# A change to a kernel

A Trainium2 kernel in raw Bass. Each change is traced through the code before it is run; then its result is given, and at the end why.

## The inputs

From the reference program:

~~~python
D_MODEL = 1024
BATCH = 1
SEQ = 1024
DEPTH = 1
GRID_W = 64
CTX_LEN = 256
HEAD_DIM = 64
A_HEADS = 8
A_KV_HEADS = 2
A_WINDOW = 128
A_BLOCK = 128
B_HEADS = 8
NA_MAX_KH = 8
NA_KW = 16
NA_ROW_BLOCK = 2
A_WIDTH = A_HEADS * HEAD_DIM
A_KV_WIDTH = A_KV_HEADS * HEAD_DIM
B_WIDTH = B_HEADS * HEAD_DIM
MIX_WIDTH = A_WIDTH + B_WIDTH
IN_COLS = A_WIDTH + 2 * A_KV_WIDTH + 3 * B_WIDTH
FFN_HIDDEN = -(-8 * D_MODEL // (3 * 256)) * 256
N_MOD = 6
ROPE_BASE = 10000.0
EPS = 1e-6
CHUNK = 64
D_MIX = D_MODEL
D_A = D_MIX // 2
D_B = D_MIX - D_A
A_HEADS_2 = 4
A_HEAD_DIM = D_A // A_HEADS_2
B_HEADS_2 = 4
B_DK = D_B // 2
B_DV = D_B
B_HEAD_K = B_DK // B_HEADS_2
B_HEAD_V = B_DV // B_HEADS_2
B_GATE_RANK = 16
B_GATE_TAU = 16.0
D_FF = 4 * D_MODEL
D_IN = 2 * D_A + 2 * B_DK + 2 * B_DV + B_GATE_RANK
_drawn_inputs = setup_inputs
def setup_inputs(seed=0):
    out = dict(first_inputs(seed))
    for name, value in second_inputs(seed + 1).items():
        if name != "x":
            out[name + "_2"] = value
    return out
def setup_inputs(seed=0):
    import zlib
    import numpy as np
    out = dict(_drawn_inputs(seed))
    spreads = {}
    factors = {'norm1_g': 4.218,
     'qn_a': 8.0,
     'kn_a': 8.0,
     'sink_a': 8.0,
     'qn_b': 8.0,
     'kn_b': 8.0,
     'rpb_b': 8.0,
     'on_a': 3.521,
     'on_b': 3.519,
     'norm2_g': 2.826,
     'gmlp_ln_g_2': 19.262,
     'gmlp_ln_b_2': 45.446,
     'gla_out_g_2': 10.122,
     'gmlp_bs_2': 8.0,
     'gmlp_out_g_2': 6.361,
     'post_mix_g_2': 2.957,
     'pre_ff_g_2': 2.773,
     'post_ff_g_2': 3.1}
    for name, (base, spread) in spreads.items():
        noise = np.random.default_rng([zlib.crc32(name.encode()), seed]).standard_normal(out[name].shape)
        drawn = base * np.exp(spread * noise) if base else spread * noise
        out[name] = __import__('jax').numpy.asarray(drawn.astype(out[name].dtype))
    for name, factor in factors.items():
        out[name] = (out[name] * factor).astype(out[name].dtype)
    return out
~~~

## The kernel

This version passes the check below. Parts that the changes do not touch are left out, as marked.

~~~python
from contextlib import ExitStack
import numpy as np
import concourse.bass as bass
from concourse import mybir
F32 = mybir.dt.float32
F32R = mybir.dt.float32r
ALU = mybir.AluOpType
ACT = mybir.ActivationFunctionType
AX_X = mybir.AxisListType.X
ds = bass.ds
P = 128
D = 1024
S = 1024
CTX = 256
NT = S // P
# ... lines 16 to 38 left out
def program(nc, t, out):
# ... lines 40 to 129 left out
    with ctx:
# ... lines 131 to 218 left out
        def norm_tile(pool, j, before, width, groups=1):
# ... lines 220 to 245 left out
        def turn_tile(pe, j, b, before, bank0=4, step=2):
# ... lines 247 to 255 left out
        def turned_hi(act, j, b, before, bank0=4, at=0, step=2):
# ... lines 257 to 259 left out
        def turned_lo(dve, j, b, before, bank0=4, at=0, step=2):
            dve.wait_ge(th_done, before + j + 1)
            dve.tensor_tensor(tile_cols(ht_lo, j + at), turned(b, bank0, step), tile_cols(ht_hi, j + at).bitcast(F32), ALU.subtract).then_inc(tl_done, 1)
        def norms_pool(pool, n, before, width, groups=1, shift=None, shifts=0):
# ... lines 264 to 274 left out
        def turn_act(act, n, before, used, at=0):
# ... lines 276 to 280 left out
        def turn_dve(dve, n, before, source, gain, shifted=False, at=0):
# ... lines 282 to 377 left out
        def heads_dve(dve, panel, before, p_next, tiles, t0, d0, sq0, n, mods=None):
# ... lines 379 to 1070 left out
        def seven(tag, n, kinds, w_up, w_down, rows_at, t_at, act_at, s_at, side_at, tiny_at, first=None):
# ... lines 1072 to 1147 left out
            def root_row(pool, j):
                pool.wait_ge(f.sq, f0.sq + j + 1)
                pool.tensor_scalar(sq_ms[:, j:j + 1], sq_sum[:, j:j + 1], 1.0 / D, EPS, ALU.mult, ALU.add).then_inc(f.ms, 1)
                pool.wait_ge(f.ms, f0.ms + j + 1)
                pool.tensor_tensor(sq_rs[:, j:j + 1], sq_ms[:, j:j + 1], neg_half[:, 0:1], ALU.pow).then_inc(f.rs, 1)
# ... lines 1153 to 1222 left out
            def weight_sum(dve, q, i):
                a11, a12, a21, a22 = w_block(q, 0, 0), w_block(q, 1, 0), w_block(q, 0, 1), w_block(q, 1, 1)
                if i == 0:
                    dve.wait_ge(f.w_in[q % 2], f0.w_in[q % 2] + 16 * (q // 2 + 1))
                    if q:
                        dve.wait_ge(f.w_lo, f0.w_lo + 7 * (q - 1) + 4)
                    out, x, y, op = w_s1[:, :, :], a21, a22, ALU.add
                elif i == 1:
                    dve.wait_ge(f.w_sum, f0.w_sum + 4 * q + 1)
                    out, x, y, op = w_s2[:, :, :], w_s1[:, :, :], a11, ALU.subtract
                elif i == 2:
                    dve.wait_ge(f.w_sum, f0.w_sum + 4 * q + 1)
                    out, x, y, op = a21, a11, a21, ALU.subtract
                else:
                    dve.wait_ge(f.w_sum, f0.w_sum + 4 * q + 2)
                    dve.wait_ge(f.w_lo, f0.w_lo + 7 * q + 2)
                    out, x, y, op = a12, a12, w_s2[:, :, :], ALU.subtract
                dve.tensor_tensor(out, x, y, op).then_inc(f.w_sum, 1)
# ... lines 1241 to 1348 left out
            def tick_dve(dve, q, b):
                for i in {P2: (0,), P6: (1,), P5: (2,), P7: (3, 4), P3: (5,), P4: (6,)}.get(b, ()):
                    join(dve, q, i)
                if q + 1 < Q:
                    weight_lo(dve, q + 1, b)
                    if b in (P1, P2, P6, P5):
                        weight_sum(dve, q + 1, {P1: 0, P2: 1, P6: 2, P5: 3}[b])
# ... lines 1356 to 1535 left out
            f.square_row, f.root_row = square_row, root_row
            f.turn_row, f.turn_block, f.row_hi, f.row_lo, f.block_hi, f.block_lo = turn_row, turn_block, row_hi, row_lo, block_hi, block_lo
            f.mix_first, f.mix_second, f.mix_third = mix_first, mix_second, mix_third
            f.load, f.weight_hi, f.weight_lo, f.weight_sum, f.product = load, weight_hi, weight_lo, weight_sum, product
# ... lines 1540 to 1597 left out
        f1 = seven("swiglu", CH1, "gu", ("w_gate", "w_up"), "w_down", k_off, (nat, nat + 16384, k_off + 32768),
                   (k_off + 8192, k_off), k_off + 16384, units(ht, 14, 24, 26, 28, 30), head_gain_at)
        def first_weights_act(act, f, before, behind):
            act.wait_ge(dense_done, before)
            for b in (P1, P2, P6, P5):
                f.weight_hi(act, 0, b)
        def first_weights_dve(dve, f):
            for i in range(3):
                f.weight_sum(dve, 0, i)
            f.weight_lo(dve, 0, P1)
            f.weight_lo(dve, 0, P2)
            f.weight_sum(dve, 0, 3)
            f.weight_lo(dve, 0, P6)
            f.weight_lo(dve, 0, P5)
        OUT_COL = [0, 1, 2, 3, 1, 0]
        OUT_PART = [(0, 0), (1, 0), (2, 0), (3, 0), (2, 4), (3, 4), (4, 4), (5, 4)]
        OUT_STAGE = [out_raw, stage, stage_x, stage, stage, stage_x]
        OUT_LANDED = {1: weights_landed(P_O + 1), 2: (w_landed_2, 64), 3: weights_landed(P_O + 3), 4: weights_landed(P_O + 4),
                      5: (w_landed_2, 80)}
        OUT_FREE = {3: D_O + 8, 4: D_O + 20, 5: D_O + 24}
        OUT_END = D_O + 32
        def out_w(x):
            return (out_hi0[:, :], out_lo0[:, :]) if x == 0 else (w_hi[:, x % 2, :], w_lo[:, x % 2, :])
        def out_load(sp, x):
            sp.dma_start(OUT_STAGE[x][:, :].rearrange("p (k n) -> p k n", k=KT),
                         panel_of(t["w_out"], OUT_COL[x] * PN)).then_inc(OUT_LANDED[x][0], 16)
        def out_split_hi(act, x):
            act.wait_ge(*OUT_LANDED[x])
            if x in OUT_FREE:
                act.wait_ge(dense_done, OUT_FREE[x])
            act.activation(out_w(x)[0], OUT_STAGE[x][:, :], ACT.Copy).then_inc(w_hi_done, 1)
        def out_split_lo(dve, x):
            dve.wait_ge(w_hi_done, P_O + x + 1)
            dve.tensor_tensor(out_w(x)[1], OUT_STAGE[x][:, :], out_w(x)[0].bitcast(F32), ALU.subtract).then_inc(w_lo_done, 1)
        def out_bank(h, i):
            return ps[:, 4 + i if h < 2 else i, 0:PN]
        def out_tile(pe, h, i):
            x, first = OUT_PART[h]
            if i == 0:
                pe.wait_ge(w_lo_done, P_O + x + 1)
            if h == 2:
                pe.wait_ge(tl_done, T_O + NT)
            else:
                pe.wait_ge(tl_done, T_O + first + i + 1)
                pe.wait_ge(dense_evac, D_O + 4 * h + i + 1 - 4)
            wh, wl = (w.rearrange("p (k n) -> p k n", k=KT) for w in out_w(x))
            for k in range(KT):
                a, b = (s[:, k, (first + i) * P:(first + i + 1) * P] for s in (ht_hi, ht_lo))
                pe.matmul(out_bank(h, i), a, wh[:, k, :], start=(k == 0), stop=False)
                pe.matmul(out_bank(h, i), a, wl[:, k, :], start=False, stop=False)
                mm = pe.matmul(out_bank(h, i), b, wh[:, k, :], start=False, stop=(k == KT - 1))
            mm.then_inc(dense_done, 1)
        def merge_sp(sp):
            def x_row(j):
                sp.wait_ge(xn_done, T_O + j + 1)
                sp.dma_start(q_nat[:, j, :], t["x"][0, j * P:(j + 1) * P, :]).then_inc(x_in[j], 16)
            def x1_row(j):
                sp.wait_ge(merged, (12 if j < 4 else 24) + j + 1)
                sp.dma_start(x1_dram[j * P:(j + 1) * P, :], q_nat[:, j, :]).then_inc(x1_stored, 16)
            sp.dma_start(mod_2[:, 0, :], mod_dram[0].partition_broadcast(P)).then_inc(g1_in, 16)
            out_load(sp, 1)
            for j in range(4):
                x_row(j)
            out_load(sp, 2)
            sp.wait_ge(w_lo_done, P_O + 2)
            out_load(sp, 3)
            for j in range(1, 3):
                sp.dma_start(mod_2[:, j, :], mod_dram[j].partition_broadcast(P)).then_inc(mod2_in, 16)
            sp.wait_ge(tr_done, T_O + NT)
            sp.dma_start(norm2[:, :], t["norm2_g"][0].partition_broadcast(P)).then_inc(norm2_in, 16)
            for j in range(4, NT):
                x_row(j)
            sp.wait_ge(w_lo_done, P_O + 4)
            out_load(sp, 5)
            out_load(sp, 4)
            for j in range(4):
                x1_row(j)
            sp.wait_ge(w_lo_done, P_O + 5)
            f1.load(sp, 0)
            sp.wait_ge(w_lo_done, P_O + 6)
            f1.load(sp, 1)
            for j in range(4, NT):
# ... lines 1680 to 1686 stand in the diff
        def merge_pe(pe):
            for h in range(8):
                for i in range(4):
                    out_tile(pe, h, i)
                    if (h, i) in OUT_TURN:
                        out_turn(pe, OUT_TURN[h, i])
                    if (h, i) in OUT_ROW:
                        f1.turn_row(pe, OUT_ROW[h, i])
            blocks_pe(pe, f1, OUT_END)
        def merge_act(act):
            def square(j):
                act.wait_ge(merged, (12 if j < 4 else 24) + j + 1)
                f1.square_row(act, j, q_nat[:, j, :])
            def row(j):
                act.wait_ge(dense_done, D_O + 16)
                f1.row_hi(act, j)
            out_hi(act, 1)
            sum_b(act, NT - 1)
            out_hi(act, 2)
            out_split_hi(act, 1)
            out_hi(act, 3)
            out_hi(act, 4)
            out_hi(act, 5)
            out_split_hi(act, 2)
            out_hi(act, 6)
            out_hi(act, 7)
            out_split_hi(act, 3)
            for j in range(4):
                square(j)
            row(0)
            out_split_hi(act, 4)
            row(1)
            row(2)
            out_split_hi(act, 5)
            row(3)
            act.wait_ge(dense_done, D_O + 28)
            for b in (P1, P2, P6, P5):
                f1.weight_hi(act, 0, b)
                if b == P2:
                    square(4)
            for j in range(5, NT):
                square(j)
            act.wait_ge(dense_done, OUT_END)
            act.wait_ge(x1_stored, 16 * NT)
            blocks_act(act, f1)
        def merge_dve(dve):
            def merge(h, i):
                x, first = OUT_PART[h]
                n, j = 4 * h + i, first + i
                cols = slice(OUT_COL[x] * PN, (OUT_COL[x] + 1) * PN)
                dve.wait_ge(dense_done, D_O + n + 1)
                if n == 0:
                    dve.wait_ge(g1_in, 16)
                if n >= 2:
                    dve.wait_ge(merged, n - 1)
                dve.tensor_tensor(tmp[:, n % 2, :], out_bank(h, i), mod_2[:, 0, cols], ALU.mult).then_inc(dense_evac, 1)
                dve.wait_ge(dense_evac, D_O + n + 1)
                if h in (0, 4):
                    dve.wait_ge(x_in[j], 32)
                dve.tensor_tensor(q_nat[:, j, cols], q_nat[:, j, cols], tmp[:, n % 2, :], ALU.add).then_inc(merged, 1)
            def modulate(k):
                if k == 0:
                    dve.wait_ge(gain2_done, 1)
                    dve.wait_ge(tr_done, T_O + NT)
                    dve.wait_ge(dense_done, D_O + 4)
                dve.wait_ge(f1.rs, k + 1)
                dve.wait_ge(merged, (12 if k < 4 else 24) + k + 1)
                dve.scalar_tensor_tensor(out=f1.row(k), in0=q_nat[:, k, :], scalar=f1.roots[:, k:k + 1], in1=mod_2[:, 2, :],
                                         op0=ALU.mult, op1=ALU.mult).then_inc(f1.scaled, 1)
                dve.wait_ge(f1.scaled, k + 1)
                dve.tensor_tensor(f1.row(k), f1.row(k), mod_2[:, 1, :], ALU.add).then_inc(f1.rows, 1)
            out_scale(dve, 2)
            out_lo(dve, 1)
            merge(0, 0)
            out_scale(dve, 3)
            out_lo(dve, 2)
            merge(0, 1)
            out_split_lo(dve, 1)
            out_scale(dve, 4)
            out_lo(dve, 3)
            merge(0, 2)
            out_scale(dve, 5)
            out_lo(dve, 4)
            merge(0, 3)
            out_scale(dve, 6)
            out_lo(dve, 5)
            merge(1, 0)
            out_scale(dve, 7)
            out_lo(dve, 6)
            merge(1, 1)
            out_split_lo(dve, 2)
            out_lo(dve, 7)
            merge(1, 2)
            merge(1, 3)
            out_split_lo(dve, 3)
            dve.wait_ge(mod2_in, 32)
            dve.wait_ge(norm2_in, 16)
            dve.scalar_tensor_tensor(out=mod_2[:, 2, :], in0=mod_2[:, 2, :], scalar=1.0, in1=norm2[:, :],
                                     op0=ALU.add, op1=ALU.mult).then_inc(gain2_done, 1)
            for h in (2, 3):
                for i in range(4):
                    merge(h, i)
            for i in range(3):
                modulate(i)
                merge(4, i)
            f1.row_lo(dve, 0)
            merge(4, 3)
            modulate(3)
            merge(5, 0)
            out_split_lo(dve, 4)
            merge(5, 1)
            f1.row_lo(dve, 1)
# ... lines 1799 to 1806 stand in the diff
            f1.row_lo(dve, 3)
            merge(6, 2)
            merge(6, 3)
            merge(7, 0)
            f1.weight_lo(dve, 0, P1)
# ... lines 1812 to 1818 stand in the diff
            modulate(5)
            f1.mix_first(dve, 0)
            merge(7, 3)
            modulate(6)
            f1.mix_first(dve, 1)
            modulate(7)
            f1.mix_first(dve, 2)
            f1.mix_first(dve, 3)
            blocks_dve(dve, f1)
        x2_dram = nc.dram_tensor("x2_dram", [S, D], F32, kind="Internal").ap()
        g2 = at("g2", [D], F32, k_off + 2048 * 16)
        gain_z = at("gain_z", [D], F32, k_off + 2048 * 18)
        x1_part = [at(f"x1_part{i}", [512], F32, x) for i, x in enumerate([rope_at, rope_at + 2048, hsq_at] + units(k_off, 15, 11, 12, 13, 14))]
        x1_in = [sem(f"x1_in{i}") for i in range(8)]
        g2_in, x2_step, x2_done, x2_last = sem("g2_in"), sem("x2_step"), sem("x2_done"), sem("x2_last")
        z0_raw = at("z0_raw", [2048], F32, k_off)
        z0_hi = at("z0_hi", [2048], F32R, k_off + 8192)
        z0_lo = at("z0_lo", [2048], F32R, k_off + 2048 * 20)
        N1 = CH1
        def x2_part(m):
            j, h = m % 4 + (4 if m // 4 in (1, 2) else 0), 1 if m < 8 else 0
            return j, h, f1.y[:, j, 512 * h:512 * (h + 1)]
        def load_x1(sp, m):
            j, h, _ = x2_part(m)
            if m >= 8:
                sp.wait_ge(x2_done, m - 7)
            sp.dma_start(x1_part[m % 8][:, :], x1_dram[j * P:(j + 1) * P, 512 * h:512 * (h + 1)]).then_inc(x1_in[m % 8], 16)
        def x2_ready(eng, j):
            if j < 4:
                eng.wait_ge(x2_done, 11 + j + 1)
            else:
                eng.wait_ge(x2_last, 2 * (j - 4) + 2)
        def swiglu_sp(sp):
            f1.up_sp(sp)
            def beside(sp, s):
                if s == N1 + 1:
                    sp.dma_start(g2[:, :], mod_dram[3].partition_broadcast(P)).then_inc(g2_in, 16)
                    sp.dma_start(gain_z[:, :], t["pre_mix_g_2"][0].partition_broadcast(P)).then_inc(gz_in, 16)
                if s == 2 * N1 + 4:
                    load_weights(sp, P_Z, panel_of(t["w_in_2"], Z_FROM[0] * PN), z0_raw[:, :].rearrange("p (k n) -> p k n", k=KT))
                for first, at_step in ((0, 3 * N1 + 3), (4, 3 * N1 + 6), (8, 5 * N1 + 2), (12, 6 * N1 + 1)):
                    if s == at_step:
                        for m in range(first, first + 4):
                            load_x1(sp, m)
            f1.down_sp(sp, beside)
        def swiglu_pool(pool):
            for j in range(NT):
                norm_tile(pool, j, T_Z, D)
        def swiglu_pe(pe):
            f1.down_pe(pe)
            pe.wait_ge(f1.y_add, 24)
            for j in range(4):
                turn_tile(pe, j, j % 2, T_Z, 0)
                f1.tail_pe(pe, j)
            pe.wait_ge(x2_last, 1)
            for j in rows_pe(pe, P_Z, 0, NT, T_Z, D_Z, bank_of=upper_bank, weights=(z0_hi, z0_lo)):
                if j < 4:
                    turn_tile(pe, j + 4, j % 2, T_Z, 0)
                if j < 3:
                    pe.wait_ge(x2_last, 2 * (j + 1) + 1)
        def swiglu_act(act):
            def beside(act, s):
                if s == 3 * N1 + 4:
                    act.wait_ge(*weights_landed(P_Z))
                    act.activation(z0_hi[:, :], z0_raw[:, :], ACT.Copy).then_inc(w_hi_done, 1)
                if 6 * N1 + 4 <= s < 6 * N1 + 8:
                    summed(s - 6 * N1 - 4)
                if s == 6 * N1 + 8:
                    turned_hi(act, 0, 0, T_Z, 0)
            def summed(j):
                x2_ready(act, j)
                sum_tile(act, j, T_Z, f1.y[:, j, :])
            f1.down_act(act, beside)
            for j in range(1, NT):
                turned_hi(act, j, j % 2, T_Z, 0)
                if j < 5:
                    summed(j + 3)
        def swiglu_dve(dve):
            def finish(m):
                j, h, part = x2_part(m)
# ... lines 1899 to 2379 left out
        def leave_pool(pool):
            for j in range(NT + 2):
# ... lines 2382 to 2386 left out
                if j >= 2:
                    f2.root_row(pool, j - 2)
# ... lines 2389 to 2625 left out
~~~

## The check

Each version is built for the chip and then run in the instruction-level simulator with its race detector on. The run must end, and the outputs must be finite and agree with the reference within bounds. A version can fail by a data race, a semaphore race, a deadlock, NaN or inf, wrong values, a read of memory that it has not written, or a refusal by the build. The simulator fills memory that was never written with NaN and refuses most reads of bytes that still belong to an earlier tile. The race detector takes semaphore waits and drains, with what follows from them, as order. Queue order serves between TensorE's matmuls and transposes, except in the row-tile case below; on another engine it does not order a compute instruction's write after an earlier compute instruction's read, whatever the distance. It also counts as data races, when nothing orders them, two engines on one PSUM bank and 32-partition quadrant, reads included; two matmuls from different row tiles of one tiling mode into one bank and quadrant; and two Pool instructions in which different Q7 cores both read or both write the same 16 partitions, the cores being counted from each operand's start partition. A wait on an engine's compute instruction covers its earlier compute instructions. Most reads of SBUF or PSUM bytes last written under another tensor's name are refused, padding included.

## Change 1, to the kernel above

~~~diff
--- before.py
+++ after.py
@@ -1680,7 +1680,13 @@
                 x1_row(j)
         def merge_pool(pool):
             norm_tile(pool, NT - 1, T_O, AW, 2)
-            for j in range(NT):
+            for j in range(4):
+                f1.root_row(pool, j)
+            for i in range(3):
+                f1.weight_sum(pool, 0, i)
+            f1.root_row(pool, 4)
+            f1.weight_sum(pool, 0, 3)
+            for j in range(5, NT):
                 f1.root_row(pool, j)
         OUT_TURN = {(0, 0): 2, (0, 1): 3, (0, 2): 4, (1, 0): 5, (1, 1): 6, (1, 2): 7}
         OUT_ROW = {(4, 2): 0, (5, 0): 1, (5, 2): 2, (6, 0): 3}
@@ -1799,8 +1805,6 @@
             merge(5, 2)
             merge(5, 3)
             f1.row_lo(dve, 2)
-            for i in range(3):
-                f1.weight_sum(dve, 0, i)
             merge(6, 0)
             out_split_lo(dve, 5)
             merge(6, 1)
@@ -1812,7 +1816,6 @@
             f1.weight_lo(dve, 0, P2)
             merge(7, 1)
             modulate(4)
-            f1.weight_sum(dve, 0, 3)
             f1.weight_lo(dve, 0, P6)
             f1.weight_lo(dve, 0, P5)
             merge(7, 2)
~~~

### Trace

1. Hunks in order.
- `merge_pool`: the root rows split into 0..3, 4 and 5..7. `f1.weight_sum(pool, 0, 0..2)` goes before root row 4 and sum 3 after it. Touched: `w_s1`, `w_s2`, blocks a11, a12, a21, a22 of q=0, and `f.w_in[0]`, `f.w_lo`, `f.w_sum`.
- `merge_dve` after `f1.row_lo(dve, 2)`: sums 0..2 leave.
- `merge_dve` after `modulate(4)`: sum 3 leaves.

2. Legality. `weight_sum` issues `dve.tensor_tensor(out, x, y, op)` on its argument, here with ADD or SUBTRACT. The blocks are DMA-loaded weights in SBUF, since DMA cannot reach PSUM, so the PSUM ban on GPSIMD is not met. `root_row` already issues `pool.tensor_tensor`. The outputs `w_s1[:, :, :]` span the full partition range; the left-out `w_block` is taken to match them.

3. Does Pool order its own four sums? The Trainium skill's GPSIMD page says consecutive Pool instructions are no barrier between Q7 cores.
- Sum 0 waits `w_in[0]` at base+16, writes w_s1, count 1.
- Sum 1 reads w_s1 behind `w_sum` ≥ 1 and writes w_s2.
- Sum 2 writes a21, read by sum 0, behind the same wait.
- Sum 3 reads w_s2 behind `w_sum` ≥ 2; sum 1 is the second Pool instruction to count.
- Sums 1 and 2 share only reads of a11, with one partition mapping. No hazard stands here.

4. Is a12 overwritten while P2 still reads it? Sum 3 waits `f.w_lo` ≥ base+2, the lows of P1 and P2. DVE issues exactly these after `merge(7, 0)`. A low subtracts the high made on Act, so P2's high is also past.

5. Are the w_s1/w_s2 bytes free earlier than before? Sum 0 used to follow `merge(5, 3)` on DVE. On Pool, `w_in[0]` comes from `f1.load(sp, 0)`, which SP issues after `sp.wait_ge(w_lo_done, P_O + 5)`, so after `out_split_lo(dve, 4)`, which follows `merge(5, 0)`. That merge waited `dense_done` ≥ D_O+21, so output groups h=0..4 and `modulate(0..3)` are behind it in the chain, `tr_done` at T_O+NT included. Arguments such as `k_off + 16384` and units 14, 24, 26, 28, 30 of `ht` are candidate homes. The latter, if `ht` is k-major, lie in columns of token tiles 0..3, last read by h=3 at D_O+16. The placement lines are left out, but both candidates' visible earlier uses lie behind D_O+21.

6. Could a later row land on the sums? `modulate(4..7)` followed sums 0..2 in the old order as well, and before the P6 and P5 lows, so rows sharing those bytes would have destroyed live data there. The move adds no such write.

7. Deadlock? Pool roots 0..3 need squares 0..3, at `merged` ≥ 13..16, met by h=0..3. They release `modulate(0..3)`, so DVE reaches `out_split_lo(dve, 4)`, SP loads, and sums 0..2 run. Root 4 needs `square(4)`, which Act issues after highs P1 and P2 and at `merged` ≥ 29, that is `merge(7, 0)`. DVE then issues lows P1 and P2, `merge(7, 1)`, and `modulate(4)` waits rs 5 from root 4. Sum 3 needs only the two lows already ahead. Highs P6 and P5 need sums 0 and 1, already issued. Act then does squares 5..7, and roots 5..7 follow sum 3. No cycle closes.

8. What did DVE lose? Waits on `w_in[0]`, `w_sum` 1 and 2, and its own `w_lo` 2. Low P6 reads w_s2, now Pool's. The high on Act must already wait for `w_sum`, as the sums were on another engine, and the low waits on the high; those lines are left out.

9. Is `w_sum` now met by two engines in either order? Pool gives 1..4, and DVE gives 5 from `weight_sum(dve, 1, 0)` in `tick_dve`. If 5 could precede Pool's 4, a wait for 4 would be ambiguous. The constants `7 * (q - 1) + 4` and `7 * q + 2` make `w_lo` count seven lows per q in order, and `weight_lo(dve, q + 1, b)` precedes the sum in that tick. So q=0's P3 low comes before it on DVE; it consumes sum 3's a12 through the high. That orders Pool's fourth increment, and its reads of w_s1 and w_s2, ahead of DVE's fifth.

10. Forecast: no fault found. The riskiest access is Pool's in-place write of a12 in sum 3, closed by `dve.wait_ge(f.w_lo, f0.w_lo + 7 * q + 2)`. The remaining risk is the handover of `w_sum` to DVE, which leans on left-out lines of `weight_hi` and `weight_lo`. A pass is expected.

Verdict before the run: it passes the check (chance of passing: 82 in 100).

### Result

The version passed the check. It also gave the right result on a Trainium2 chip.

## Why change 1 passed

A near version deadlocked:

~~~text
DeadlockException: Deadlock detected!
simulate(): machine quiescent with 33 timeline(s) still parked — deadlock:
  core 0 I-15906: parked on SemWait { wait: SyncWait { sync_type: semaphore, id: 120, ant_name: Some("ff_turned"), wait_mode: sem_ge_imm, wait_value: Some(1), wait_reg: None }, receive_overhead_ns: 8 }
  core 0 I-17399: parked on SemWait { wait: SyncWait { sync_type: semaphore, id: 108, ant_name: Some("ff_rs"), wait_mode: sem_ge_imm, wait_value: Some(1), wait_reg: None }, receive_overhead_ns: 11 }
[cut]
~~~

From that version to this one:

~~~diff
--- before.py
+++ after.py
@@ -1681,10 +1681,11 @@
         def merge_pool(pool):
             norm_tile(pool, NT - 1, T_O, AW, 2)
+            for j in range(4):
+                f1.root_row(pool, j)
             for i in range(3):
                 f1.weight_sum(pool, 0, i)
-            for j in range(4):
-                f1.root_row(pool, j)
+            f1.root_row(pool, 4)
             f1.weight_sum(pool, 0, 3)
-            for j in range(4, NT):
+            for j in range(5, NT):
                 f1.root_row(pool, j)
         OUT_TURN = {(0, 0): 2, (0, 1): 3, (0, 2): 4, (1, 0): 5, (1, 1): 6, (1, 2): 7}
~~~

The weak place is Pool's order. `weight_sum(pool, 0, 0)` starts with a wait on `f.w_in[0]`, which `f1.load(sp, 0)` presumably increments (its body is left out). SP issues that load after `sp.wait_ge(w_lo_done, P_O + 5)`, met by `out_split_lo(dve, 4)`. On DVE that stands after `modulate(0)` to `modulate(3)`, and `modulate(0)` has `dve.wait_ge(f1.rs, k + 1)`, so 1, which only `root_row(pool, 0)` supplies.

Here `for j in range(4): f1.root_row(pool, j)` comes first on Pool. Those rows need only squares at `merged` 13 to 16, so the chain runs down to the load and the sums.

The near version put the three sums first. Pool then waits for the load, SP for `w_lo_done`, DVE for `f1.rs` ≥ 1, and Pool's root row 0 sits behind the waiting sum. The message agrees: I-17399 is parked on `ff_rs` with value 1, likely `modulate(0)`; I-15906 on `ff_turned` with value 1 likely follows from it, as no row is made.

Moving root row 4 ahead of sum 3 is not needed against this cycle: sum 3's two lows precede `modulate(4)`. That order alone was not run.

The rule, that queued instructions start in order so waits can form a cycle, rests on the Trainium skill's page on PSUM, which calls the ScalarE, VectorE and GpSimdE queues strict FIFO; the message agrees with it.

The trace in hindsight. Step 7 decided it: "They release `modulate(0..3)`, so DVE reaches `out_split_lo(dve, 4)`, SP loads, and sums 0..2 run" is the chain that the near version closes into a cycle. Step 10 ranked the a12 write as riskiest instead.

Step 6 is false in placing `modulate(4..7)` "before the P6 and P5 lows": only `modulate(4)` stands there; 5, 6 and 7 come after both lows, so its argument covers one row.

Steps 5, 8 and 9 rest on left-out lines: where `w_s1` and `w_s2` lie, what the P6 low reads, where the q=0 P3 low is issued. The pass settles for the simulator that no race or overwrite is met there; the chip gave the right result too.

To carry over. When work that waits for a load moves to another engine's queue, follow what issues that load back to its waits, and check that nothing queued behind the moved work is needed to reach it.
